# A change to a kernel

A Trainium2 kernel in Tile for eight cores. Each change is traced through the code before it is run; then its result is given, and at the end why.

## The inputs

From the reference program:

~~~python
D_MODEL = 1024
BATCH = 1
SEQ = 256
DEPTH = 2
MIX_WIDTH = D_MODEL // 2
N_BRANCH = 3
A_WIDTH = MIX_WIDTH
A_BLOCKS = 8
A_BLOCK = A_WIDTH // A_BLOCKS
A_CONV = 4
A_C = 8.0
B_HEADS = 4
B_DK = MIX_WIDTH // B_HEADS
B_DV = MIX_WIDTH // B_HEADS
B_WIDTH = B_HEADS * B_DV
B_CONV = 4
B_CHUNK = 64
C_HEADS = 4
C_DV = MIX_WIDTH // C_HEADS
C_DK = C_DV // 2
C_WIDTH = C_HEADS * C_DV
C_RANK = 16
C_TAU = 16.0
C_CHUNK = 64
FFN_HIDDEN = -(-(8 * D_MODEL) // (3 * 256)) * 256
IN_SPLITS = (
    A_WIDTH, A_WIDTH,
    3 * B_HEADS * B_DK, B_WIDTH, B_HEADS, B_HEADS,
    C_HEADS * C_DK, C_HEADS * C_DK, C_WIDTH, C_RANK, C_WIDTH,
    N_BRANCH * D_MODEL,
)
IN_WIDTH = sum(IN_SPLITS)
kernel_name = "hybrid_rglru_gdn_gla_deepnorm"
~~~

## The kernel

This version passes the check below. Parts that the changes do not touch are left out, as marked.

~~~python
import math
from concourse import mybir
import concourse.bass as bass
AF = mybir.ActivationFunctionType
ALU = mybir.AluOpType
BF = mybir.dt.bfloat16
F32 = mybir.dt.float32
I32 = mybir.dt.int32
U8 = mybir.dt.uint8
GROUPS = [list(range(8))]
L = 2
ALPHA = (2.0 * L) ** 0.25
C8 = ("core_a", "core_b", "hbm")
C4 = ("core_b", "hbm")
NEG = -1.0e30
LNEXP = "natural_log_exp_and_others"
SILU = "silu_and_others"
def input_shard_spec():
    return {
        "w_branch": (None, None, None, C8),
        "w_out": (None, None, C8),
        "ffn_w1": (None, None, C8),
        "ffn_w3": (None, None, C8),
        "ffn_w2": (None, None, C8),
        "a_conv_w": (None, None, C4),
        "a_conv_b": (None, C4),
        "a_b_r": (None, C4),
        "a_b_i": (None, C4),
        "a_lambda": (None, C4),
        "a_w_r": (None, C4, None, None),
        "a_w_i": (None, C4, None, None),
        "b_a_log": (None, C4),
        "b_dt_bias": (None, C4),
        "c_w_g2": (None, None, C4),
        "c_b_g2": (None, C4),
    }
def kernel(tc, ins, outs):
    nc = tc.nc
    out = outs[0]
    pid = nc.partition_id()
    spid = pid
    h4 = spid % 4
    s2 = spid // 4
    import contextlib
    st = contextlib.ExitStack()
    with st:
# ... lines 47 to 52 left out
        def T(shape, dt=F32, name="t"):
            cnt[0] += 1
            if in_layer[0] == "arm":
                sz = (4 if dt in (F32, I32) else 2)
                for d in shape[1:]:
                    sz *= d
                sz = -(-sz // 256) * 256 if sz > 64 else 64
                name = "arm%d" % sz
                k = occ.get(name, 0)
                occ[name] = k + 1
                if sz == 1024:
                    k %= 30
                return pool.tile(shape, dt, name="%s_%d" % (name, cnt[0]), tag="%s@%d" % (name, k))
            if in_layer[0]:
                k = occ.get(name, 0)
                occ[name] = k + 1
                if name in ("u1", "u3", "fth", "tg_"):
                    k %= 2
                return pool.tile(shape, dt, name="%s_%d" % (name, cnt[0]), tag="%s@%d" % (name, k))
            if name in ("xt", "xT", "y", "gth"):
                k = {"xt": 0, "xT": 0}.get(name, occ.setdefault(name, 0))
                occ[name] = occ.get(name, 0) + 1
                if name == "y":
                    k %= 2
                if name == "gth":
                    k = 0
                return pool.tile(shape, dt, name="%s_%d" % (name, cnt[0]), tag="%s@%d" % ({"xt": "mT"}.get(name, name), k))
            return pool.tile(shape, dt, name="%s_%d" % (name, cnt[0]))
        def PS(dt=F32, hold=False):
            cnt[0] += 1
            if hold:
                return psp.tile([128, 512], F32, name="ph_%d" % cnt[0], tag="psh")
            pk[0] += 1
            return psp.tile([128, 512 if dt == F32 else 1024], dt, name="ps_%d" % cnt[0], tag="ps%d" % (pk[0] % 5))
        def PG(i):
            cnt[0] += 1
            return psp.tile([128, 512], F32, name="pg_%d" % cnt[0], tag="pg%d" % i)
        V, A, G, PE, SP = nc.vector, nc.scalar, nc.gpsimd, nc.tensor, nc.sync
        mm = PE.matmul
        xt = T([128, 2, 1024], BF, "xt")
        A.dma_start(out=xt[:], in_=ins["x"][0].rearrange("(b p) f -> p b f", p=128))
        w_in = ins["w_in"]
        wm = []
        wg = []
        wbr, wout, w1, w3, w2 = [], [], [], [], []
        def col(l, off, n):
            return w_in[l][:, bass.ds(off, n)].rearrange("(k p) c -> p k c", p=128)
        for l in range(L):
            m = T([128, 8, 656], BF, "wm")
            wm.append(m)
            g_ = T([128, 8, 384], BF, "wg")
            wg.append(g_)
            wbr.append(T([128, 12, 128], BF, "wbr"))
            wout.append(T([128, 8, 128], BF, "wout"))
            w1.append(T([128, 8, 352], BF, "w1"))
            w3.append(T([128, 8, 352], BF, "w3"))
            w2.append(T([128, 8, 3, 128], BF, "w2"))
        def load_win(l):
            m = wm[l]
            SP.dma_start(out=m[:, :, 128:256], in_=col(l, 1536 + h4 * 128 - s2 * 1536, 128))
            SP.dma_start(out=m[:, :, 640:656], in_=col(l, 3072 + s2 * 1032, 16))
            SP.dma_start(out=m[:, :, 0:128], in_=col(l, 1024 + h4 * 128 + s2 * 2568, 128))
            SP.dma_start(out=m[:, :, 256:384], in_=col(l, 2048 + h4 * 128 + s2 * 2072, 128))
            SP.dma_start(out=m[:, :, 384:512], in_=col(l, 2560 + h4 * 128 - s2 * 2048, 128))
            SP.dma_start(out=m[:, :, 512:576], in_=col(l, 3080 + h4 * 64, 64))
            SP.dma_start(out=m[:, :, 576:640], in_=col(l, 3336 + h4 * 64, 64))
        def load_gates(l):
            for i in range(3):
                SP.dma_start(out=wg[l][:, :, i * 128:(i + 1) * 128], in_=col(l, 4632 + i * 1024 + spid * 128, 128))
        def load_rest(l):
            SP.dma_start(out=wbr[l][:], in_=ins["w_branch"][l].rearrange("g (t p) d -> p (g t) d", p=128))
            SP.dma_start(out=wout[l][:], in_=ins["w_out"][l].rearrange("(t p) d -> p t d", p=128))
            SP.dma_start(out=w1[l][:], in_=ins["ffn_w1"][l].rearrange("(t p) d -> p t d", p=128))
            SP.dma_start(out=w3[l][:], in_=ins["ffn_w3"][l].rearrange("(t p) d -> p t d", p=128))
            v = ins["ffn_w2"][l].rearrange("(r q) d -> q r d", q=352)
            SP.dma_start(out=w2[l][:, :, 0, :], in_=v[0:128])
            SP.dma_start(out=w2[l][:, :, 1, :], in_=v[128:256])
            SP.dma_start(out=w2[l][0:96, :, 2, :], in_=v[256:352])
        rows = T([128, 128], BF, "rows")
        G.memset(rows[:], 0.0)
        prow = {}
        nrow = [0]
        def addrows(name, n, src):
            r = nrow[0]
            prow[name] = r
            A.dma_start(out=rows[r:r + n, 0:src.shape[-1]], in_=src)
            nrow[0] += n
        load_win(0)
        for l in range(L):
            addrows(("bconv", l), 12, ins["b_conv_w"][l].rearrange("t (j c) -> t j c", j=3)[:, :, bass.ds(h4 * 128, 128)])
        addrows("aconv", 8, ins["a_conv_w"].rearrange("l t c -> (l t) c"))
        for n in ("a_conv_b", "a_b_r", "a_b_i", "a_lambda", "b_norm_w", "c_norm_w", "c_b_g2"):
            addrows(n, 2, ins[n][:, :])
        addrows("gate_b", 6, ins["gate_b"].rearrange("l (i d) -> (l i) d", i=3)[:, bass.ds(spid * 128, 128)])
        for n in ("ln1_g", "ln1_b", "ln2_g", "ln2_b"):
            addrows((n, "own"), 2, ins[n][:, bass.ds(spid * 128, 128)])
        rows2 = T([64, 128], BF, "rows2")
        prow2 = {}
        for i, (n, l) in enumerate((("ln1_g", 0), ("ln1_b", 0), ("ln2_g", 0), ("ln2_b", 0), ("ln1_g", 1), ("ln1_b", 1), ("ln2_g", 1), ("ln2_b", 1))):
            prow2[(n, l)] = i * 8
            A.dma_start(out=rows2[i * 8:(i + 1) * 8, :], in_=ins[n][l].rearrange("(k c) -> k c", k=8))
        xo = T([128, 2, 128], BF, "xo")
        A.dma_start(out=xo[:], in_=ins["x"][0].rearrange("(b p) f -> p b f", p=128)[:, :, bass.ds(spid * 128, 128)])
        alog = T([128, 2], BF, "alog")
        A.dma_start(out=alog[:], in_=ins["b_a_log"].rearrange("l o -> o l").broadcast_to([128, 2]))
        dtb = T([128, 2], BF, "dtb")
        A.dma_start(out=dtb[:], in_=ins["b_dt_bias"].rearrange("l o -> o l").broadcast_to([128, 2]))
        wr = T([128, L, 128], BF, "wr")
        wi = T([128, L, 128], BF, "wi")
        G.memset(wr[:], 0.0)
        G.memset(wi[:], 0.0)
        for j in range(2):
            A.dma_start(out=wr[j * 64:(j + 1) * 64, :, j * 64:(j + 1) * 64], in_=ins["a_w_r"][:, j].rearrange("l i j -> i l j"))
            A.dma_start(out=wi[j * 64:(j + 1) * 64, :, j * 64:(j + 1) * 64], in_=ins["a_w_i"][:, j].rearrange("l i j -> i l j"))
        wg2 = T([16, L, 64], BF, "wg2")
        A.dma_start(out=wg2[:], in_=ins["c_w_g2"].rearrange("l r k -> r l k"))
        load_gates(0)
        load_rest(0)
        load_win(1)
        gbrow = T([2, 1024], BF, "gbrow")
        A.dma_start(out=gbrow[0:1, :], in_=ins["ln2_g"][1:2, :])
        A.dma_start(out=gbrow[1:2, :], in_=ins["ln2_b"][1:2, :])
        identf = T([128, 128], F32, "identf")
        G.memset(identf[:], 0.0)
        G.affine_select(out=identf[:], in_=identf[:], pattern=[[-1, 128]], compare_op=ALU.not_equal, fill=1.0, base=0, channel_multiplier=1)
        identb = T([128, 128], BF, "identb")
        V.tensor_copy(out=identb[:], in_=identf[:])
        onesf = T([128, 256], F32, "onesf")
        V.memset(onesf[:], 1.0)
        onesb = T([128, 128], BF, "onesb")
        V.memset(onesb[:], 1.0)
        zb = T([128, 128], BF, "zb")
        G.memset(zb[:], 0.0)
        m_ji = T([128, 128], BF, "m_ji")
        G.affine_select(out=m_ji[:], in_=zb[:], pattern=[[1, 128]], compare_op=ALU.is_gt, fill=NEG, base=0, channel_multiplier=-1)
        m_at = T([128, 128], BF, "m_at")
        G.affine_select(out=m_at[:], in_=zb[:], pattern=[[1, 128]], compare_op=ALU.is_ge, fill=NEG, base=0, channel_multiplier=-1)
        m_jj = T([128, 3, 128], BF, "m_jj")
        m_aa = T([128, 3, 128], BF, "m_aa")
        for b in range(2):
            V.tensor_copy(out=m_jj[:, b, :], in_=m_ji[:])
            V.tensor_copy(out=m_aa[:, b, :], in_=m_at[:])
# ... lines 195 to 197 left out
        G.affine_select(out=triu[:], in_=onesf[:, 0:128], pattern=[[1, 128]], compare_op=ALU.is_ge, fill=0.0, base=0, channel_multiplier=-1)
        mk8 = T([128, 128], U8, "mk8")
        V.tensor_copy(out=mk8[:], in_=triu[:])
        bd = T([128, 128], F32, "bd")
        G.affine_select(out=bd[:].rearrange("p (b c) -> p b c", b=8), in_=onesf[:, 0:128].rearrange("p (b c) -> p b c", b=8), pattern=[[-16, 8], [0, 16]], compare_op=ALU.is_ge, fill=0.0, base=0, channel_multiplier=1)
        G.affine_select(out=bd[:].rearrange("p (b c) -> p b c", b=8), in_=bd[:].rearrange("p (b c) -> p b c", b=8), pattern=[[16, 8], [0, 16]], compare_op=ALU.is_ge, fill=0.0, base=15, channel_multiplier=-1)
        bdn = T([128, 128], F32, "bdn")
        V.tensor_scalar(out=bdn[:], in0=bd[:], scalar1=-1.0, scalar2=1.0, op0=ALU.mult, op1=ALU.add)
        bd2 = T([128, 2, 128], BF, "bd2")
        bdn2 = T([128, 2, 128], BF, "bdn2")
        id2 = T([128, 2, 128], BF, "id2")
        for b in range(2):
            V.tensor_copy(out=bd2[:, b, :], in_=bd[:])
            V.tensor_copy(out=bdn2[:, b, :], in_=bdn[:])
            V.tensor_copy(out=id2[:, b, :], in_=identb[:])
        eps6 = T([128, 1], F32, "eps6")
        V.memset(eps6[:], 1e-6)
        pt = PS(BF)
        PE.transpose(pt[:, 0:128], rows[:], identb[:])
        prm = T([128, 128], F32, "prm")
        V.tensor_copy(out=prm[:], in_=pt[:, 0:128])
        pt2 = PS(BF)
        PE.transpose(pt2[:, 0:64], rows2[:], identb[0:64, 0:64])
        lngb = T([128, 8, 8], BF, "lngb")
        V.tensor_copy(out=lngb[:], in_=pt2[:, 0:64].rearrange("p (w k) -> p k w", w=8))
        def P(name, off=0, n=128):
            return prm[0:n, prow[name] + off:prow[name] + off + 1]
        alogf = T([128, 2], F32, "alogf")
        A.activation(alogf[:], alog[:], AF.Exp)
        dtbf = T([128, 2], F32, "dtbf")
        V.tensor_copy(out=dtbf[:], in_=dtb[:])
        half = T([128, 128], F32, "half")
        V.tensor_scalar(out=half[:], in0=prm[:], scalar1=0.5, scalar2=None, op0=ALU.mult)
        def PH(name, off=0, n=128):
            return half[0:n, prow[name] + off:prow[name] + off + 1]
        xT = [T([128, 8, 256], BF, "xT"), None]
        for k in range(8):
            p = PS(BF)
            for b in range(2):
                PE.transpose(p[:, b * 128:(b + 1) * 128], xt[:, b, k * 128:(k + 1) * 128], identb[:])
            (V.tensor_copy if k % 2 else A.copy)(xT[0][:, k, :], p[:, 0:256])
        p = PS(BF)
        for b in range(2):
            PE.transpose(p[:, b * 128:(b + 1) * 128], xo[:, b, :], identb[:])
        xal = T([128, 256], F32, "xal")
        V.tensor_scalar(out=xal[:], in0=p[:, 0:256], scalar1=ALPHA, scalar2=None, op0=ALU.mult)
        act = {"bb": None, "since": [], "pre": None}
        def nosync(a, b):
            tc.add_manual_dep(a, b.name, mybir.DependencyInfo(mybir.DependencyClass.NoSync, mybir.DependencyReason.DATA), reason="table order")
        def _act_bb():
            bb = nc.cur_bb
            if act["bb"] is not bb:
                act.update(bb=bb, since=[], pre=None)
        def ACTV(*a, **k):
            _act_bb()
            ins = A.activation(*a, **k)
            if act["pre"] is not None:
                nosync(ins.ins, act["pre"])
            act["since"].append(ins.ins)
            return ins
        def table(name, after=()):
            _act_bb()
            p = A.preload_act_table_set(name)
            for q in act["since"]:
                nosync(p.ins, q)
            if act["pre"] is not None:
                nosync(p.ins, act["pre"])
            for q in after:
                nosync(p.ins, q.ins)
            act.update(since=[], pre=p.ins)
        table(LNEXP)
        sp4 = T([128, 2, L], F32, "sp4")
        nl = T([128, L], F32, "nl")
        V.tensor_scalar(out=nl[:], in0=prm[:, prow["a_lambda"]:prow["a_lambda"] + L], scalar1=-1.0, scalar2=None, op0=ALU.mult)
        ybuf = T([128, 256], BF, "ybuf")
        yac = T([128, 2, 256], BF, "yac")
# ... lines 274 to 276 left out
        def allgathers(*prs):
            with tc.collective(replica_groups=GROUPS, shared_outs=[d for d, _, _ in prs], sems=len(prs)) as cc:
                for sem, (d, s_, pat) in zip(cc.sems, prs):
                    cc.remote_dma_broadcast_einops(d, s_, remote_sem=sem, repeat=pat)
                for sem, (d, s_, pat) in zip(cc.sems, prs):
                    cc.wait_inc(sem, 16, acquire=[d])
        def allgather(dst, src, pat="R p f -> S p R f"):
            allgathers((dst, src, pat))
        def softplus_tiny(y, n, w):
            na = T([128, w], F32, "sp")
            V.scalar_tensor_tensor(out=na[0:n], in0=y, scalar=-1.0, in1=y, op0=ALU.mult, op1=ALU.min)
            e = T([128, w], F32, "sp")
            ACTV(e[0:n], na[0:n], AF.Exp)
            l1 = T([128, w], F32, "sp")
            ACTV(l1[0:n], e[0:n], AF.Ln, bias=1.0)
            r = T([128, w], F32, "sp")
            V.scalar_tensor_tensor(out=r[0:n], in0=y, scalar=0.0, in1=l1[0:n], op0=ALU.max, op1=ALU.add)
            return r
        sp = softplus_tiny(nl[:], 128, L)
        V.tensor_scalar(out=sp4[:, 0, :], in0=sp[:], scalar1=4.0, scalar2=None, op0=ALU.mult)
        V.tensor_scalar(out=sp4[:, 1, :], in0=sp[:], scalar1=-4.0, scalar2=None, op0=ALU.mult)
        table(SILU)
        dgb, dga = [], []
        dgb = [T([128, 3, 4, 128], BF, "dgb")] * L
        dga = [T([128, 4, 128], BF, "dga")] * L
        def make_dg(l):
            for j in (1, 0, 2):
                for t in range(4):
                    V.tensor_scalar(out=dgb[l][:, j, t, :], in0=identb[:], scalar1=P(("bconv", l), t * 3 + j), scalar2=None, op0=ALU.mult)
                if j == 1:
                    for t in range(4):
                        V.tensor_scalar(out=dga[l][:, t, :], in0=identb[:], scalar1=P("aconv", l * 4 + t), scalar2=None, op0=ALU.mult)
        make_dg(0)
        def proj(x, wt, c0, n, fold, ps=None, o=0, main=True, tail=True):
            if ps is None:
                ps = PS()
            if main:
                for k in range(8):
                    mm(ps[0:n, o:o + 256], lhsT=wt[:, k, c0:c0 + n], rhs=x[:, k, :], start=(k == 0), stop=(k == 7 and fold is None))
            if tail and fold is not None:
                crow = fold["crow"][id(wt)]
                mm(ps[0:n, o:o + 256], lhsT=crow[0:2, c0:c0 + n], rhs=fold["ms"][0:2, :], start=False, stop=True)
            return ps
        def evict(o, ps, fold, eng=None):
            if fold is None:
                (eng or V.tensor_copy)(o, ps)
            else:
                n = ps.shape[0]
                V.tensor_tensor(out=o, in0=ps, in1=fold["rs"][0:n, :], op=ALU.mult)
        crows = {}
        for l in range(L):
            for nm, wt, n in (("wm", wm, 656), ("wg", wg, 384), ("w1", w1, 352), ("w3", w3, 352)):
                if l == 0 and nm in ("wm", "wg"):
                    continue
                crows[id(wt[l])] = T([2, n], BF, "crow")
        def make_crow(which, wt, n):
            cr = crows[id(wt)]
            for c in range(0, n, 512):
                e = min(n, c + 512)
                ps = PS()
                for k in range(8):
                    mm(ps[0:2, 0:e - c], lhsT=lngb[:, k, which:which + 2], rhs=wt[:, k, c:e], start=(k == 0), stop=(k == 7))
                A.copy(cr[:, c:e], ps[0:2, 0:e - c])
        def conv_pe(buf, dg):
            ps = PS()
            for t in range(4):
                mm(ps[:, 0:256], lhsT=dg[:, t, :], rhs=buf[:, t:t + 256], start=(t == 0), stop=(t == 3))
            return ps
        def sig_exp(x, s=None):
            s = T([128, 256], F32, "sg") if s is None else s
            ACTV(s[:], x, AF.Exp, scale=-1.0)
            ACTV(s[:], s[:], AF.Ln, bias=1.0)
            ACTV(s[:], s[:], AF.Exp, scale=-1.0)
            return s
        def rmsgate(pso, gz, dst):
            sq = T([128, 256], BF, "rsq")
            ACTV(sq[:], pso, AF.Square)
            pss = PS()
            mm(pss[:, 0:256], lhsT=onesb[:], rhs=sq[:], start=True, stop=True)
            t = T([128, 256], F32, "rt")
            V.tensor_tensor(out=t[:], in0=pso, in1=gz[:], op=ALU.mult)
            lv = T([128, 256], F32, "rl")
            ACTV(lv[:], pss[:, 0:256], AF.Ln, scale=1.0 / 128, bias=eps6[:])
            rs = T([128, 256], F32, "rr")
            ACTV(rs[:], lv[:], AF.Exp, scale=-0.5)
            return V.tensor_tensor(out=dst, in0=t[:], in1=rs[:], op=ALU.mult)
        class Gates:
            def __init__(self, l, x, fold, pgs):
                self.l, self.x, self.fold = l, x, fold
                self.ps = pgs
                self.ops = []
                for i in range(3):
                    ps, o = self.ps[i // 2], (i % 2) * 256
                    for k in range(8):
                        self.ops.append((ps, o, i, k))
                    if fold is not None:
                        self.ops.append((ps, o, i, 8))
            def fill(self, n):
                for ps, o, i, k in self.ops[:n]:
                    if k < 8:
                        mm(ps[:, o:o + 256], lhsT=wg[self.l][:, k, i * 128:(i + 1) * 128], rhs=self.x[:, k, :], start=(k == 0), stop=(k == 7 and self.fold is None))
                    else:
                        mm(ps[:, o:o + 256], lhsT=self.fold["crow"][id(wg[self.l])][0:2, i * 128:(i + 1) * 128], rhs=self.fold["ms"][0:2, :], start=False, stop=True)
                self.ops = self.ops[n:]
            def finish(self, last=None):
                self.fill(99)
                with (tc.issue_after(last.ins) if last is not None else contextlib.nullcontext()):
                    self.evict()
            def evict(self):
                table(SILU)
                for i in (0, 2, 1):
                    src = self.ps[i // 2][:, (i % 2) * 256:(i % 2) * 256 + 256]
                    if self.fold is not None:
                        u = T([128, 256], F32, "ug")
                        evict(u[:], src, self.fold)
                        src = u[:]
                    ACTV(gth[:, i, :], src, AF.Tanh, scale=0.5, bias=PH("gate_b", self.l * 3 + i))
        def branch_b1(l, x, fold, pg1, pp):
            w = wm[l]
            dg = dgb[l]
            r = {}
            def silu_e(ps):
                xc = T([128, 256], F32, "xc")
                V.tensor_scalar(out=xc[:], in0=ps, scalar1=-80.0, scalar2=None, op0=ALU.max)
                return xc, sig_exp(xc[:])
# ... lines 402 to 408 left out
            def clamp(ps, xc=None):
                xc = T([128, 256], F32, "xc") if xc is None else xc
                V.tensor_scalar(out=xc[:], in0=ps, scalar1=-80.0, scalar2=None, op0=ALU.max)
                return xc
# ... lines 413 to 417 left out
            for b in range(2):
                for k in range(8):
                    mm(pcol[:, 4 + b * 2:6 + b * 2], lhsT=x[:, k, b * 128:(b + 1) * 128], rhs=wab[l][:, k, :], start=(k == 0), stop=(k == 7 and fold is None))
                if fold is not None:
                    mm(pcol[:, 4 + b * 2:6 + b * 2], lhsT=fold["ms"][0:2, b * 128:(b + 1) * 128], rhs=cab[:], start=False, stop=True)
            pcq = conv_pe(bufq, dg[:, 0])
            pcv = conv_pe(bufv, dg[:, 2])
            y4 = T([128, 4], F32, "y4")
            for b in range(2):
                sc = fold["cols"][:, b, 2:3] if fold is not None else 1.0
                V.tensor_scalar(out=y4[:, b:b + 1], in0=pcol[:, 4 + b * 2:5 + b * 2], scalar1=sc, scalar2=None, op0=ALU.mult)
                V.tensor_scalar(out=y4[:, 2 + b:3 + b], in0=pcol[:, 5 + b * 2:6 + b * 2], scalar1=sc, scalar2=dtbf[:, l:l + 1], op0=ALU.mult, op1=ALU.add)
# ... lines 430 to 437 left out
            def sumsq(t, i):
                sq = T([128, 256], BF, "sq")
                V.tensor_tensor(out=sq[:], in0=t[:], in1=t[:], op=ALU.mult)
                for b in range(2):
                    mm(pcol[:, i * 2 + b:i * 2 + b + 1], lhsT=sq[:, b * 128:(b + 1) * 128], rhs=onesb[:, 0:1], start=True, stop=True)
# ... lines 443 to 473 left out
            def scores(ps, t):
                mm(ps[:, 0:128], lhsT=k_[:, 0:128], rhs=t[:, 0:128], start=True, stop=True)
                mm(ps[:, 128:256], lhsT=k_[:, 128:256], rhs=t[:, 128:256], start=True, stop=True)
                mm(ps[:, 256:384], lhsT=k_[:, 0:128], rhs=t[:, 128:256], start=True, stop=True)
            def dec_mask(pa, m):
                mm(pa[:, 0:384], lhsT=identb[:], rhs=m[:].rearrange("p a b -> p (a b)"), start=True, stop=False)
            def dec_bc(pa, which, i):
                mm(pa[:, i * 128:(i + 1) * 128], lhsT=ccols[:, which, min(i, 1):min(i, 1) + 1].broadcast_to([128, 128]), rhs=identf[:], start=False, stop=(i == 2))
            def dec_exp(pa, e, i):
                ACTV(e[:, i * 128:(i + 1) * 128], pa[:, i * 128:(i + 1) * 128], AF.Exp, bias=ccols[:, 2, i % 2:i % 2 + 1])
# ... lines 484 to 517 left out
        def side_1(r):
            lnss, ccols, cg, NTb, pkk, e = (r[n] for n in ("lnss", "ccols", "cg", "NTb", "pkk", "e"))
            V.tensor_tensor(out=NTb[:, 2, :], in0=pkk[:, 256:384], in1=e[:, 256:384], op=ALU.mult)
            t = T([128, 2], F32, "c2")
            V.tensor_scalar(out=t[:], in0=lnss[:, 0:2], scalar1=-0.5, scalar2=-0.5 * math.log(128.0), op0=ALU.mult, op1=ALU.add)
            V.tensor_tensor(out=ccols[:, 1, :], in0=cg[:], in1=t[:], op=ALU.add)
            PE.transpose(r["ptn"][:, 256:384], NTb[:, 2, :], identb[:])
        def side_v1(r):
            v = T([128, 256], BF, "s")
            V.tensor_tensor(out=v[:], in0=r["xcv"][:], in1=r["sgv"][:], op=ALU.mult)
            return v
        def side_v2(r, v):
            rh, beta = r["rh"], r["beta"]
            ptv = PS(BF)
            for b in range(2):
                PE.transpose(ptv[:, b * 128:(b + 1) * 128], v[:, b * 128:(b + 1) * 128], identb[:])
            for b in range(2):
                ACTV(rh[:, b, :], ptv[:, b * 128:(b + 1) * 128], AF.Copy, scale=beta[:, b:b + 1])
        def side_z(r):
            V.scalar_tensor_tensor(out=r["gz"][:], in0=r["sgz"][:], scalar=P("b_norm_w", r["l"]), in1=r["zc"][:], op0=ALU.mult, op1=ALU.mult)
        def branch_b2(r, gates):
            Dn, Dt, X1, Ln_, rh, att = r["Dn"], r["Dt"], r["X1"], r["Ln_"], r["rh"], r["att"]
            def as3(p, a=2):
                return p[:, 0:a * 128].rearrange("p (a b) -> p a b", a=a)
            def prod(lhs, rhs, eng, acc=None, name="sqn"):
                ps = PS()
                for b in range(2):
                    mm(ps[:, b * 128:(b + 1) * 128], lhsT=lhs[:, b, :], rhs=rhs[:, b, :], start=True, stop=True)
                o = T([128, 2, 128], BF, name)
                if acc is not None:
                    V.tensor_tensor(out=o[:], in0=as3(ps), in1=acc[:], op=ALU.add)
                else:
                    eng(o[:], as3(ps))
                return o
            def vc(o, i):
                V.tensor_copy(out=o, in_=i)
            def wide(lhs, R):
                ps = PS()
                mm(ps[:, 0:128], lhsT=lhs[:, 0, :], rhs=R[:, 0, :], start=True, stop=True)
                mm(ps[:, 128:384], lhsT=lhs[:, 1, :], rhs=R[:, 1:3, :].rearrange("p a b -> p (a b)"), start=True, stop=True)
                return as3(ps, 3)
# ... lines 559 to 581 left out
            M = prod(TDt, Ln_, vc)
# ... lines 583 to 600 left out
            U = T([128, 3, 128], BF, "W3")
# ... lines 602 to 614 left out
        def branch_ac(l, x, fold, pp):
            w = wm[l]
            dg = dga[l]
            table(SILU)
            buf, ag = cbuf[:, 1], pp
            pc = conv_pe(buf, dg)
            xab = T([128, 256], BF, "xab")
            V.tensor_scalar(out=xab[:], in0=pc[:, 0:256], scalar1=P("a_conv_b", l), scalar2=None, op0=ALU.add)
            xaf = T([128, 256], F32, "xaf")
            ACTV(xaf[:], pc[:, 0:256], AF.Identity, bias=P("a_conv_b", l))
            sqg = T([128, 256], F32, "sqg")
            ACTV(sqg[:], ag[:], AF.Square)
# ... lines 627 to 629 left out
            psri = PS()
            mm(psri[:, 0:256], lhsT=wr[:, l, :], rhs=xab[:], start=True, stop=True)
            mm(psri[:, 256:512], lhsT=wi[:, l, :], rhs=xab[:], start=True, stop=True)
            thr = T([128, 256], F32, "thr")
            ACTV(thr[:], psri[:, 0:256], AF.Tanh, scale=0.5, bias=PH("a_b_r", l))
            thi = T([128, 256], F32, "thi")
            ACTV(thi[:], psri[:, 256:512], AF.Tanh, scale=0.5, bias=PH("a_b_i", l))
            V.tensor_scalar(out=sqg[:], in0=sqg[:], scalar1=0.044715, scalar2=1.0, op0=ALU.mult, op1=ALU.add)
            V.tensor_tensor(out=sqg[:], in0=sqg[:], in1=ag[:], op=ALU.mult)
# ... lines 639 to 643 left out
            pl = PS()
            mm(pl[0:64, 0:256], lhsT=wg2[:, l, :], rhs=gb[:], start=True, stop=True)
            xx = T([64, 256], F32, "xx")
            V.tensor_scalar(out=xx[:], in0=pl[0:64, 0:256], scalar1=P("c_b_g2", l, 64), scalar2=None, op0=ALU.add)
            na = T([64, 256], F32, "na")
            V.scalar_tensor_tensor(out=na[:], in0=xx[:], scalar=-1.0, in1=xx[:], op0=ALU.mult, op1=ALU.min)
            vb = cbuf[:, 0, 3:259]
            r2 = T([128, 256], F32, "r2")
            ACTV(r2[:], cbuf[:, 2, 3:259], AF.Silu)
            table(LNEXP)
            e = T([64, 256], F32, "e")
            ACTV(e[:], na[:], AF.Exp)
# ... lines 656 to 693 left out
            U = T([128, 2, 128], BF, "Uc")
# ... lines 695 to 697 left out
            gz = T([128, 256], F32, "gzc")
            G.tensor_scalar(out=gz[:], in0=r2[:], scalar1=P("c_norm_w", l), scalar2=None, op0=ALU.mult)
            pat = PS()
            mm(pat[:, 0:128], lhsT=kk[:, 0, :], rhs=qq[:, 0, :], start=True, stop=True)
# ... lines 702 to 722 left out
        def stats_send(z, gname, l, xdst):
            zg = T([128, 256], BF, "zg")
            V.tensor_scalar(out=zg[:], in0=z[:], scalar1=prm[:, prow[(gname + "_g", "own")] + l:prow[(gname + "_g", "own")] + l + 1], scalar2=None, op0=ALU.mult)
            zbt = T([128, 256], BF, "zbt")
            A.copy(zbt[:], z[:])
            sq = T([128, 256], BF, "zsq")
            ACTV(sq[:], z[:], AF.Square)
            pst = PS()
            for b in range(2):
                mm(pst[:, b:b + 1], lhsT=zbt[:, b * 128:(b + 1) * 128], rhs=onesb[:, 0:1], start=True, stop=True)
            for b in range(2):
                mm(pst[:, 2 + b:3 + b], lhsT=sq[:, b * 128:(b + 1) * 128], rhs=onesb[:, 0:1], start=True, stop=True)
            sts = T([128, 4], F32, "sts")
            V.tensor_copy(out=sts[:], in_=pst[:, 0:4])
            sta = T([128, 8, 4], F32, "sta")
            allgathers((xdst[:], zg[:], "R p f -> S p R f"), (sta[:], sts[:], "R p f -> S p R f"))
            return sta
# ... lines 740 to 756 left out
        def ms_rows(colsb):
            pm = PS()
            for b in range(2):
                mm(pm[0:2, b * 128:(b + 1) * 128], lhsT=colsb[:, b, 0:2], rhs=identb[:], start=True, stop=True)
            ms = T([2, 256], BF, "ms")
            A.copy(ms[:], pm[0:2, 0:256])
            return ms
        def fold_state(sta):
            cols, colsb = stats_cols(sta)
            ms = ms_rows(colsb)
            pr = PS()
            for b in range(2):
                mm(pr[:, b * 128:(b + 1) * 128], lhsT=cols[:, b, 2:3].broadcast_to([128, 128]), rhs=identf[:], start=True, stop=True)
            rs = T([128, 256], F32, "rs")
            V.tensor_copy(out=rs[:], in_=pr[:, 0:256])
            return {"rs": rs, "ms": ms, "cols": cols, "crow": crows}
        def own_norm(z, fold, gname, l, pool=False):
            xn = T([128, 256], F32, "xn")
            xa_ = T([128, 256], F32, "xa_")
            o = prow[(gname + "_g", "own")] + l
            ob = prow[(gname + "_b", "own")] + l
            pr = PS()
            for b in range(2):
                mm(pr[:, b * 128:(b + 1) * 128], lhsT=fold["cols"][:, b, 0:1].broadcast_to([128, 128]), rhs=identf[:], start=True, stop=True)
            if pool:
                A.copy(xn[:], pr[:, 0:256])
                G.tensor_tensor(out=xn[:], in0=xn[:], in1=z[:], op=ALU.add)
                E = G
            else:
                V.tensor_tensor(out=xn[:], in0=z[:], in1=pr[:, 0:256], op=ALU.add)
                E = V
            E.tensor_tensor(out=xn[:], in0=xn[:], in1=fold["rs"][:], op=ALU.mult)
            E.tensor_scalar(out=xa_[:], in0=xn[:], scalar1=alp[:, o:o + 1], scalar2=alp[:, ob:ob + 1], op0=ALU.mult, op1=ALU.add)
            return xa_
        alp = T([128, 128], F32, "alp")
        V.tensor_scalar(out=alp[:], in0=prm[:], scalar1=ALPHA, scalar2=None, op0=ALU.mult)
# ... lines 793 to 797 left out
        with tc.manual_schedule(engines={mybir.EngineType.PE, mybir.EngineType.DVE, mybir.EngineType.Activation}):
            for l in range(L):
# ... lines 800 to 803 left out
                pp = T([128, 256], F32, "pp")
                V.tensor_scalar(out=wab[l][:, :, 0:1], in0=wm[l][:, :, bass.ds(640 + h4, 1)], scalar1=-1.0, scalar2=None, op0=ALU.mult)
                V.tensor_copy(out=wab[l][:, :, 1:2], in_=wm[l][:, :, bass.ds(644 + h4, 1)])
                if l > 0:
                    cr = crows[id(wm[l])]
                    V.tensor_scalar(out=cab[:, 0:1], in0=cr[0:2, bass.ds(640 + h4, 1)], scalar1=-1.0, scalar2=None, op0=ALU.mult)
                    V.tensor_copy(out=cab[:, 1:2], in_=cr[0:2, bass.ds(644 + h4, 1)])
                pend = []
                for i, c in ((1, 128), (0, 0), (2, 256), (3, 384)):
                    ps = proj(x, wm[l], c, 128, fold, tail=False)
                    pend.append((i, c, ps))
                    if i == 1 and l > 0:
                        continue
                    if i == 0 and l > 0:
                        fold = fold_state(sta)
                    for i_, c_, ps_ in pend:
                        proj(x, wm[l], c_, 128, fold, ps=ps_, main=False)
                        evict(cbuf[:, i_, 3:259] if i_ < 3 else pp[:], ps_[:, 0:256], fold, A.copy if i_ in (0, 3) else None)
                    pend = []
                if l > 0:
                    xal = own_norm(z2, fold, "ln2", l - 1, pool=True)
                    for wt in (wbr, wout, w1, w3, w2):
                        G.tensor_copy(out=wt[1][:].rearrange("p a b -> p (a b)")[0:1, 0:1] if wt is not w2 else w2[1][0:1, 0, 0, 0:1], in_=fold["rs"][0:1, 0:1])
                    load_rest(1)
                with tc.If(pid < 4) as cmp:
                    in_layer[0] = "arm"
                    r = branch_b1(l, x, fold, pgs[1], pp)
                    saved = dict(occ)
                with cmp.Else():
                    keep = {k: v for k, v in occ.items() if not k.startswith("arm")}
                    occ.clear()
                    for k in list(saved):
                        if k.startswith("arm"):
                            occ[k] = saved[k]
                    occ.update(keep)
                    occ["arm1024"] = 0
                    branch_ac(l, x, fold, pp)
                    saved2 = dict(occ)
                in_layer[0] = True
                if l == 0:
                    pass
                ya = T([128, 3, 8, 256], BF, "hT")[:, 0:2].rearrange("p a (c b) f -> p (a c) b f", b=2)
                allgather(ya, yac[:], "R p b f -> S p R b f")
                with tc.If(pid < 4) as cmp:
# ... lines 848 to 856 left out
                allgather(yb[:], ybuf[:])
                tg = []
                for gi in (0, 2):
                    ps = PS()
                    for t in range(4):
                        mm(ps[:, 0:256], lhsT=wbr[l][:, gi * 4 + t, :], rhs=ya[:, 4 + t, gi // 2, :], start=(t == 0), stop=(t == 3))
                    o = T([128, 256], F32, "tg")
                    V.scalar_tensor_tensor(out=o[:], in0=gth[:, gi, :], scalar=1.0, in1=ps[:, 0:256], op0=ALU.add, op1=ALU.mult)
                    tg.append(o)
                V.tensor_tensor(out=tg[0][:], in0=tg[0][:], in1=tg[1][:], op=ALU.add)
                ps = PS()
                for t in range(4):
                    mm(ps[:, 0:256], lhsT=wbr[l][:, 4 + t, :], rhs=yb[:, t, :], start=(t == 0), stop=(t == 3))
                V.scalar_tensor_tensor(out=tg[1][:], in0=gth[:, 1, :], scalar=1.0, in1=ps[:, 0:256], op0=ALU.add, op1=ALU.mult)
                mg = T([128, 256], BF, "mg")
                mgi = V.tensor_tensor(out=mg[:], in0=tg[0][:], in1=tg[1][:], op=ALU.add)
                mT = T([128, 8, 256], BF, "mT")
                allgather(mT[:], mg[:])
                table(LNEXP, [mgi])
                make_crow(l * 4, w1[l], 352)
                ps = PS()
                for k in range(8):
                    mm(ps[:, 0:256], lhsT=wout[l][:, k, :], rhs=mT[:, k, :], start=(k == 0), stop=(k == 7))
                z = T([128, 256], F32, "z")
                V.scalar_tensor_tensor(out=z[:], in0=ps[:, 0:256], scalar=0.5, in1=xal[:], op0=ALU.mult, op1=ALU.add)
                x1T = T([128, 8, 256], BF, "x1T")
                sta = stats_send(z, "ln1", l, x1T)
                make_crow(l * 4, w3[l], 352)
                occ["hT"] = 0
                hT = T([128, 3, 8, 256], BF, "hT")
                pf = []
                f1 = {"crow": crows}
                xal1 = None
                hbs = []
                for b in range(3):
                    n = 128 if b < 2 else 96
                    ps1 = proj(x1T, w1[l], b * 128, n, f1, tail=False)
                    if b == 0:
                        f1 = fold_state(sta)
                        table(SILU)
                        if l == 0:
                            G.tensor_copy(out=wg[1][0:1, 0, 0:1], in_=f1["rs"][0:1, 0:1])
                            load_gates(1)
                    ps3 = proj(x1T, w3[l], b * 128, n, f1, tail=False)
                    for ps, wt in ((ps1, w1[l]), (ps3, w3[l])):
                        proj(x1T, wt, b * 128, n, f1, ps=ps, main=False)
                    u1 = T([128, 256], F32, "u1")
                    evict(u1[0:n], ps1[0:n, 0:256], f1)
                    th = T([128, 256], F32, "fth")
                    ACTV(th[0:n], u1[0:n], AF.Silu)
                    hb = T([128, 256], BF, "hb")
                    V.tensor_tensor(out=hb[0:n], in0=th[0:n], in1=ps3[0:n, 0:256], op=ALU.mult)
                    hbs.append((hT[0:n, b], hb[0:n], "R p f -> S p R f"))
                    if b == 0:
                        xal1 = own_norm(z, f1, "ln1", l)
                table(LNEXP)
                allgathers(*hbs)
                if l < L - 1:
                    make_crow(l * 4 + 2, wm[l + 1], 656)
                    make_dg(l + 1)
                ps = PS()
                for b in range(3):
                    n = 128 if b < 2 else 96
                    for r_ in range(8):
                        mm(ps[:, 0:256], lhsT=w2[l][0:n, r_, b, :], rhs=hT[0:n, b, r_, :], start=(b == 0 and r_ == 0), stop=(b == 2 and r_ == 7))
                z2 = T([128, 256], F32, "z2f")
                V.tensor_tensor(out=z2[:], in0=ps[:, 0:256], in1=f1["rs"][:], op=ALU.mult)
                V.tensor_tensor(out=z2[:], in0=z2[:], in1=xal1[:], op=ALU.add)
                if l < L - 1:
                    in_layer[0] = False
                    xT[l + 1] = T([128, 8, 256], BF, "xT")
                    in_layer[0] = True
                    sta = stats_send(z2, "ln2", l, xT[l + 1])
                    make_crow(l * 4 + 2, wg[l + 1], 384)
                    fold = {"crow": crows}
                else:
                    occ["x1T"] = 0
                    zT = T([128, 8, 256], BF, "x1T")
                    sta = stats_send(z2, "ln2", l, zT)
                    cols = None
                    pss = []
                    for b in range(2):
                        for hf in range(2):
                            ps = PS()
                            pss.append((b, hf, ps))
                            mm(ps[:, 0:512], lhsT=zb[:], rhs=wm[1][:, 0, 0:512], start=True, stop=False)
                            for r_ in range(4):
                                mm(ps[:, r_ * 128:(r_ + 1) * 128], lhsT=zT[:, hf * 4 + r_, b * 128:(b + 1) * 128], rhs=identb[:], start=False, stop=False)
                    cols, colsb = stats_cols(sta)
                    ms = ms_rows(colsb)
                    occ["yb"] = 0
                    ot = T([128, 2, 1024], BF, "yb")
                    for b, hf, ps in pss:
                        mm(ps[:, 0:512], lhsT=ms[0:2, b * 128:(b + 1) * 128], rhs=gbrow[0:2, hf * 512:(hf + 1) * 512], start=False, stop=True)
                        o = ot[:, b, hf * 512:(hf + 1) * 512]
                        if hf:
                            V.tensor_scalar(out=o, in0=ps[:, 0:512], scalar1=cols[:, b, 2:3], scalar2=None, op0=ALU.mult)
                        else:
                            ACTV(o, ps[:, 0:512], AF.Copy, scale=cols[:, b, 2:3])
                        (SP if hf else A).dma_start(out=out[0][b * 128:(b + 1) * 128, hf * 512:(hf + 1) * 512], in_=o)
~~~

## The check

Each version is built for the chip and then run in the instruction-level simulator with its race detector on. The run must end, and the outputs must be finite and agree with the reference within bounds. A version can fail by a data race, a semaphore race, a deadlock, NaN or inf, wrong values, a read of memory that it has not written, or a refusal by the build. The simulator fills memory that was never written with NaN and refuses most reads of bytes that still belong to an earlier tile. Tile gives a tile its slot at its first write; tiles of one tag take their slots in the order in which the code first writes them, while other ready work may be reordered; a deadlock over slots is found when the kernel is built.

## Change 1, to the kernel above

~~~diff
--- before.py
+++ after.py
@@ -90,7 +90,7 @@
         V, A, G, PE, SP = nc.vector, nc.scalar, nc.gpsimd, nc.tensor, nc.sync
         mm = PE.matmul
         xt = T([128, 2, 1024], BF, "xt")
-        A.dma_start(out=xt[:], in_=ins["x"][0].rearrange("(b p) f -> p b f", p=128))
+        SP.dma_start(out=xt[:], in_=ins["x"][0].rearrange("(b p) f -> p b f", p=128))
         w_in = ins["w_in"]
         wm = []
         wg = []
@@ -135,43 +135,55 @@
         def addrows(name, n, src):
             r = nrow[0]
             prow[name] = r
-            A.dma_start(out=rows[r:r + n, 0:src.shape[-1]], in_=src)
+            SP.dma_start(out=rows[r:r + n, 0:src.shape[-1]], in_=src)
             nrow[0] += n
-        load_win(0)
+        def wcol(l, i):
+            m = wm[l]
+            SP.dma_start(out=(m[:, :, 128:256], m[:, :, 640:656], m[:, :, 0:128], m[:, :, 256:384], m[:, :, 384:512], m[:, :, 512:576], m[:, :, 576:640])[i], in_=(
+                col(l, 1536 + h4 * 128 - s2 * 1536, 128), col(l, 3072 + s2 * 1032, 16), col(l, 1024 + h4 * 128 + s2 * 2568, 128),
+                col(l, 2048 + h4 * 128 + s2 * 2072, 128), col(l, 2560 + h4 * 128 - s2 * 2048, 128), col(l, 3080 + h4 * 64, 64), col(l, 3336 + h4 * 64, 64))[i])
+        wcol(0, 0)
         for l in range(L):
             addrows(("bconv", l), 12, ins["b_conv_w"][l].rearrange("t (j c) -> t j c", j=3)[:, :, bass.ds(h4 * 128, 128)])
         addrows("aconv", 8, ins["a_conv_w"].rearrange("l t c -> (l t) c"))
-        for n in ("a_conv_b", "a_b_r", "a_b_i", "a_lambda", "b_norm_w", "c_norm_w", "c_b_g2"):
+        for n in ("a_conv_b", "a_b_r", "a_b_i", "a_lambda"):
+            addrows(n, 2, ins[n][:, :])
+        wcol(0, 1)
+        for n in ("b_norm_w", "c_norm_w", "c_b_g2"):
             addrows(n, 2, ins[n][:, :])
         addrows("gate_b", 6, ins["gate_b"].rearrange("l (i d) -> (l i) d", i=3)[:, bass.ds(spid * 128, 128)])
         for n in ("ln1_g", "ln1_b", "ln2_g", "ln2_b"):
             addrows((n, "own"), 2, ins[n][:, bass.ds(spid * 128, 128)])
-        rows2 = T([64, 128], BF, "rows2")
-        prow2 = {}
-        for i, (n, l) in enumerate((("ln1_g", 0), ("ln1_b", 0), ("ln2_g", 0), ("ln2_b", 0), ("ln1_g", 1), ("ln1_b", 1), ("ln2_g", 1), ("ln2_b", 1))):
-            prow2[(n, l)] = i * 8
-            A.dma_start(out=rows2[i * 8:(i + 1) * 8, :], in_=ins[n][l].rearrange("(k c) -> k c", k=8))
-        xo = T([128, 2, 128], BF, "xo")
-        A.dma_start(out=xo[:], in_=ins["x"][0].rearrange("(b p) f -> p b f", p=128)[:, :, bass.ds(spid * 128, 128)])
+        wcol(0, 2)
         alog = T([128, 2], BF, "alog")
-        A.dma_start(out=alog[:], in_=ins["b_a_log"].rearrange("l o -> o l").broadcast_to([128, 2]))
+        SP.dma_start(out=alog[:], in_=ins["b_a_log"].rearrange("l o -> o l").broadcast_to([128, 2]))
         dtb = T([128, 2], BF, "dtb")
-        A.dma_start(out=dtb[:], in_=ins["b_dt_bias"].rearrange("l o -> o l").broadcast_to([128, 2]))
+        SP.dma_start(out=dtb[:], in_=ins["b_dt_bias"].rearrange("l o -> o l").broadcast_to([128, 2]))
         wr = T([128, L, 128], BF, "wr")
         wi = T([128, L, 128], BF, "wi")
         G.memset(wr[:], 0.0)
         G.memset(wi[:], 0.0)
         for j in range(2):
-            A.dma_start(out=wr[j * 64:(j + 1) * 64, :, j * 64:(j + 1) * 64], in_=ins["a_w_r"][:, j].rearrange("l i j -> i l j"))
-            A.dma_start(out=wi[j * 64:(j + 1) * 64, :, j * 64:(j + 1) * 64], in_=ins["a_w_i"][:, j].rearrange("l i j -> i l j"))
+            SP.dma_start(out=wr[j * 64:(j + 1) * 64, :, j * 64:(j + 1) * 64], in_=ins["a_w_r"][:, j].rearrange("l i j -> i l j"))
+            SP.dma_start(out=wi[j * 64:(j + 1) * 64, :, j * 64:(j + 1) * 64], in_=ins["a_w_i"][:, j].rearrange("l i j -> i l j"))
+        wcol(0, 3)
+        wcol(0, 4)
         wg2 = T([16, L, 64], BF, "wg2")
-        A.dma_start(out=wg2[:], in_=ins["c_w_g2"].rearrange("l r k -> r l k"))
+        SP.dma_start(out=wg2[:], in_=ins["c_w_g2"].rearrange("l r k -> r l k"))
+        wcol(0, 5)
+        wcol(0, 6)
+        rows2 = T([64, 128], BF, "rows2")
+        for i, n in enumerate(("ln1_g", "ln1_b", "ln2_g", "ln2_b")):
+            SP.dma_start(out=rows2[i * 16:(i + 1) * 16, :], in_=ins[n].rearrange("l (k c) -> (l k) c", k=8))
+        xo = T([128, 2, 128], BF, "xo")
+        SP.dma_start(out=xo[:], in_=ins["x"][0].rearrange("(b p) f -> p b f", p=128)[:, :, bass.ds(spid * 128, 128)])
         load_gates(0)
         load_rest(0)
-        load_win(1)
+        for i in range(3):
+            wcol(1, i)
         gbrow = T([2, 1024], BF, "gbrow")
-        A.dma_start(out=gbrow[0:1, :], in_=ins["ln2_g"][1:2, :])
-        A.dma_start(out=gbrow[1:2, :], in_=ins["ln2_b"][1:2, :])
+        SP.dma_start(out=gbrow[0:1, :], in_=ins["ln2_g"][1:2, :])
+        SP.dma_start(out=gbrow[1:2, :], in_=ins["ln2_b"][1:2, :])
         identf = T([128, 128], F32, "identf")
         G.memset(identf[:], 0.0)
         G.affine_select(out=identf[:], in_=identf[:], pattern=[[-1, 128]], compare_op=ALU.not_equal, fill=1.0, base=0, channel_multiplier=1)
@@ -219,7 +231,7 @@
         pt2 = PS(BF)
         PE.transpose(pt2[:, 0:64], rows2[:], identb[0:64, 0:64])
         lngb = T([128, 8, 8], BF, "lngb")
-        V.tensor_copy(out=lngb[:], in_=pt2[:, 0:64].rearrange("p (w k) -> p k w", w=8))
+        V.tensor_copy(out=lngb[:].rearrange("p k (l w) -> p w l k", l=2), in_=pt2[:, 0:64].rearrange("p (w l k) -> p w l k", w=4, l=2))
         def P(name, off=0, n=128):
             return prm[0:n, prow[name] + off:prow[name] + off + 1]
         alogf = T([128, 2], F32, "alogf")
~~~

### Trace

1. The diff in order, without judgement.
 - Hunk 1: the load of `xt` moves from the `A` queue to the `SP` queue.
 - Hunk 2a: `addrows` issues on `SP`; its destinations are rows of `rows`.
 - Hunk 2b: `load_win(0)` goes. A new `wcol(l, i)` picks one of seven column blocks of `wm[l]`. Calls `wcol(0, 0)` to `wcol(0, 6)` are spread among the small loads.
 - Hunk 2c: the seven-name `addrows` loop is split into four and three names.
 - Hunk 2d: `rows2` moves later, gets four loads of 16 rows instead of eight of 8, and `prow2` disappears.
 - Hunk 2e: `xo`, `alog`, `dtb`, `wr`, `wi`, `wg2`, `gbrow` load on `SP`.
 - Hunk 2f: `load_win(1)` becomes `for i in range(3): wcol(1, i)`.
 - Hunk 3: the copy into `lngb` gets rearranged views on both sides.

2. Queue moves. Do `SP` loads into `wr` race with `G.memset(wr[:], 0.0)`, or `addrows` with the memset of `rows`? Each memset is written before its load in the code, and both name the same tile, so Tile records the write-after-write and emits the semaphore. The dynamic offsets `h4` and `spid` were already used on `SP` in `load_gates` and `load_win`. No DMA here transposes or casts: all destinations are BF. The Trainium skill's DMA page lets SP or ACT issue plain copies, both onto the same 16 engines, with no order from the queue; the order needed comes from semaphores. Closed by Tile's dependency tracking.

3. Row indices. Does the split loop shift `prow`? Old order: bconv 0 at 0, bconv 1 at 12, aconv at 24, then a_conv_b 32, a_b_r 34, a_b_i 36, a_lambda 38, b_norm_w 40, c_norm_w 42, c_b_g2 44, gate_b 46, then the own rows at 52, 54, 56, 58; total 60. The new order calls `addrows` in the same sequence, and `wcol` does not touch `nrow`. The indices are equal, and 60 fits in 128 rows.

4. `rows2` and `lngb`. Does the new layout still match `lngb[:, k, which:which + 2]`? New row = i*16 + l*8 + k, with i over ln1_g, ln1_b, ln2_g, ln2_b; "l (k c) -> (l k) c" gives 16 rows of 128. After `PE.transpose`, column (w, l, k) = w*16 + l*8 + k. The copy reads it as `p w l k` and writes to `lngb` viewed with "(l w)" of length 8, so to index l*4 + w.
 First: row 0, ln1_g, l=0, k=0 goes to k=0, index 0. Middle: row 43 = 2*16 + 1*8 + 3, ln2_g, l=1, k=3 goes to index 6. Last: row 63, ln2_b, l=1, k=7 goes to index 7.
 The old row order gave index 0 to 3 for layer 0 and 4 to 7 for layer 1, the same. Shapes are [128, 4, 2, 8] on both sides, with one PSUM input and an SBUF output on VectorE, which is legal. `identb[0:64, 0:64]` still fits 64 rows. The `prow2` name has no printed reader.

5. `wcol` pairs for layer 0. Destinations and sources by i: 0: 128:256 from 1536; 1: 640:656 from 3072; 2: 0:128 from 1024; 3: 256:384 from 2048; 4: 384:512 from 2560; 5: 512:576 from 3080; 6: 576:640 from 3336. These match `load_win` line by line, offsets included. For l=0 all of i = 0 to 6 are called, covering 0:656 without a gap. Building all seven `col` views per call only creates access patterns; one `dma_start` is issued.

6. Layer 1. Does something still write all of `wm[1]`? The replacement is

 `for i in range(3): wcol(1, i)`

 Trip 0 writes columns 128:256, trip 1 writes 640:656, trip 2 writes 0:128. The loop ends there. Blocks i = 3, 4, 5, 6, columns 256:384, 384:512, 512:576 and 576:640, are not written. That is 384 columns out of 656, in each of 8 k planes.

7. Is there another writer? `load_win` is still defined, but both of its printed calls are removed: `load_win(0)` and `load_win(1)`. `load_rest(1)` in the layer loop writes `wbr`, `wout`, `w1`, `w3`, `w2` only; `load_gates(1)` writes `wg[1]`. The tickle copies in layer 1 loop over `(wbr, wout, w1, w3, w2)`, not `wm`. The omitted parts are unchanged text, so none can call `wcol`, a new name; whether one calls `load_win(1)` cannot be read, though the old program had already loaded the whole of `wm[1]` at the start. `wm[0]` and `wm[1]` are separate tiles named `wm_%d`, both allocated at setup, so layer 0 data does not sit there.

8. First read of the missing bytes. At the end of layer 0, `if l < L - 1: make_crow(l * 4 + 2, wm[l + 1], 656)`. Here l=0, which=2, n=656. First chunk c=0, e=512:

 `mm(ps[0:2, 0:e - c], lhsT=lngb[:, k, which:which + 2], rhs=wt[:, k, c:e], ...)`

 With k=0 the moving operand is `wm[1][:, 0, 0:512]`; columns 256:512 have had no write. k=3 and k=7 read the same gap in their planes. The second chunk, c=512, e=656, reads 512:640, also unwritten; only 640:656 of it is loaded. A deliberate postponement would need the other four blocks before this line, and no printed line issues them.

9. Consequences past that read. In layer 1, `(2, 256), (3, 384)` in the projection loop call `proj(x, wm[1], c, 128, ...)` on unwritten weights. The last block also uses `rhs=wm[1][:, 0, 0:512]` against `zb`, and zero times NaN is NaN. The simulator fills never-written memory with NaN, so a finite wrong result is not what follows.

10. Ordering of faults. No lost wait was found in steps 2 to 5, and no slot cycle: all moved tiles are single-use setup tiles. The missing load is met on all cores and on every schedule, since nothing writes those columns. The class is a read of never-written memory, at `make_crow(2, wm[1], 656)`; NaN in the values is the same fault's follow-on. Forecast: the check fails at that read, reported either as unwritten memory or, less likely, as NaN.

Verdict before the run: it reads memory that it has not written, or goes out of bounds (chance of passing: 4 in 100).

### Result

The version read memory that it had not written, or went out of bounds.

~~~text
concourse.bass_interp.WorkerFailure: Worker process crashed during simulation: 1 (exit code 1), 2 (exit code 1), 3 (exit code 1), 4 (exit code 1), 5 (exit code 1), 6 (exit code 1), 7 (exit code 1), 8 (exit code 1)
Worker 1 raised RuntimeError: Attempt to read data for sbuf tensor wm_9_116 (id: 14) accessed memory that's partially uninitialized
(The other workers' errors are in this exception's `raised`, and on stderr.)
~~~

## Trying a fix

Steps 6 to 8 found this fault. Counting T calls from `xt` as 1 makes `wm_9` in the message `wm[1]`; likely, since the counter's start is left out. "Partially uninitialized" fits three blocks of seven, 272 of 656 columns. The repair is the full seven-block count.

~~~diff
--- before.py
+++ after.py
@@ -180,5 +180,5 @@
         load_gates(0)
         load_rest(0)
-        for i in range(3):
+        for i in range(7):
             wcol(1, i)
         gbrow = T([2, 1024], BF, "gbrow")
~~~

With seven trips, blocks 3 to 6 fill columns 256:640 of `wm[1]`, so `make_crow` and the layer 1 projections read loaded weights. Four plain loads are added on `SP`, into disjoint columns of a tile that already exists, so no space is added and no wait can close a cycle. Layer 0 ran up to this read, and steps 3 to 5 cover the rest of the change. The small risk left is a fault in layer 1 that this one hid. Chance of passing: 95 in 100.

The patched version passed the check.

The run confirms that loading all seven blocks of `wm[1]` cures the fault; it was not run on a chip. "Layer 0 ran up to this read" is inferred: the message names a tile, not an instruction. Given up is any postponement of blocks 3 to 6: all seven now load at setup. Layer 0, before `make_crow(l * 4 + 2, wm[l + 1], 656)`, is another place for those four. The reordering of the other loads stays.

## Why change 1 failed

The rule that decides the case is that most reads of a tile's bytes pass the check only after those bytes have been written through that tile. It comes from the message and from the check. The read in `make_crow` has stood there all along; in the passing kernel `load_win(1)` filled the whole tile first.

A chip would be harmed (not run): by the code, layer 1 would multiply by weights never fetched.

The trace in hindsight. Steps 6 and 8 decided it and hold: step 6 ran `wcol(1, i)` for trips 0, 1 and 2 and named the four blocks left out, and step 8 carried the gap to `make_crow`. That reader remains likely, since the message names the tile and not the instruction. Step 7 left open whether an omitted line calls `load_win(1)`; the result shows that none did so in time. Step 10's "all moved tiles are single-use setup tiles" is too broad: the load of `xt` moved too, and `{"xt": "mT"}` in `T` gives `xt` the tag that `mT` uses later. Its load still comes before `mT` in the code, so no slot cycle follows from the move, and the patched version built and passed. Step 2's "casts: all destinations are BF" leans on source dtypes that are not printed; the old `A` queue was HWDGE too, so the move adds no cast question. No second fault was named, and the patched version showed none.

To carry over. When one loader is split into numbered pieces, list the indices called for each layer against the full set, and find a load of every missing piece before the first read of its columns.
